# A change to a kernel

A Trainium2 kernel in raw Bass. Each change is traced through the code before it is run; then its result is given, and at the end why.

## The inputs

From the reference program:

~~~python
D_MODEL = 1024
BATCH = 1
SEQ = 1024
DEPTH = 2
N_EVEN = (DEPTH + 1) // 2
N_ODD = DEPTH // 2
NORM_EPS = 1e-6
A_HEADS = 4
A_DK = 128
A_DV = 128
A_WIDTH = A_HEADS * A_DK
A_CHUNK = 32
B_HEADS = 4
B_HD = 128
B_WIDTH = B_HEADS * B_HD
B_DILATIONS = ((128, 1), (512, 4), (2048, 16))
ROPE_THETA = 10000.0
IN_AB_WIDTH = 4 * A_WIDTH + 3 * B_WIDTH
MIX_WIDTH = A_WIDTH + B_WIDTH
C_GROUP = 16
C_GROUPS = D_MODEL // C_GROUP
C_STATE = 64
C_CHUNK = 128
C_MIN_NEG_RE = -1e-4
MEM_LEN = 256
X_HEADS = 4
X_HD = D_MODEL // X_HEADS
D_FF = -(-8 * D_MODEL // (3 * 256)) * 256
kernel_name = "hybrid_hgrn2_dilated_s5_block"
_drawn_inputs = setup_inputs
def setup_inputs(seed: int = 0) -> dict:
    key = jax.random.key(seed)
    ks = jax.random.split(key, 24)
    f32 = jnp.float32
    nrm = lambda k, shape, scale: jax.random.normal(k, shape, f32) * scale
    return {
        "x": nrm(ks[0], (BATCH, SEQ, D_MODEL), 1.0),
        "mem": nrm(ks[1], (BATCH, MEM_LEN, D_MODEL), 1.0),
        "norm_w": 1.0 + nrm(ks[2], (DEPTH, 6, D_MODEL), 0.05),
        "mem_norm_w": 1.0 + nrm(ks[3], (DEPTH, D_MODEL), 0.05),
        "ab_w_in": nrm(ks[4], (N_EVEN, D_MODEL, IN_AB_WIDTH), D_MODEL ** -0.5),
        "ab_w_out": nrm(ks[5], (N_EVEN, MIX_WIDTH, D_MODEL), MIX_WIDTH ** -0.5),
        "hgrn_lb_logits": nrm(ks[6], (DEPTH + 1, A_WIDTH), 0.1),
        "hgrn_out_norm_w": 1.0 + nrm(ks[7], (N_EVEN, A_WIDTH), 0.05),
        "s5_lambda_re": -0.5 + nrm(ks[8], (N_ODD, C_GROUPS, C_STATE), 0.01),
        "s5_lambda_im": np.pi * jnp.arange(C_STATE, dtype=f32) + nrm(ks[9], (N_ODD, C_GROUPS, C_STATE), 0.01),
        "s5_log_dt": jax.random.uniform(ks[10], (N_ODD, C_GROUPS), f32, math.log(1e-3), math.log(1e-1)),
        "s5_b_re": nrm(ks[11], (N_ODD, C_GROUPS, C_STATE, C_GROUP), (2 * C_GROUP) ** -0.5),
        "s5_b_im": nrm(ks[12], (N_ODD, C_GROUPS, C_STATE, C_GROUP), (2 * C_GROUP) ** -0.5),
        "s5_c_re": nrm(ks[13], (N_ODD, C_GROUPS, C_GROUP, C_STATE), 2.0 ** -0.5),
        "s5_c_im": nrm(ks[14], (N_ODD, C_GROUPS, C_GROUP, C_STATE), 2.0 ** -0.5),
        "s5_d": nrm(ks[15], (N_ODD, D_MODEL), 1.0),
        "s5_w_glu": nrm(ks[16], (N_ODD, D_MODEL, 2 * D_MODEL), D_MODEL ** -0.5),
        "xattn_wq": nrm(ks[17], (DEPTH, D_MODEL, D_MODEL), D_MODEL ** -0.5),
        "xattn_wkv": nrm(ks[18], (DEPTH, D_MODEL, 2 * D_MODEL), D_MODEL ** -0.5),
        "xattn_wo": nrm(ks[19], (DEPTH, D_MODEL, D_MODEL), D_MODEL ** -0.5),
        "ffn_w_in": nrm(ks[20], (DEPTH, D_MODEL, 2 * D_FF), D_MODEL ** -0.5),
        "ffn_w_out": nrm(ks[21], (DEPTH, D_FF, D_MODEL), D_FF ** -0.5),
    }
def setup_inputs(seed=0):
    import zlib
    import numpy as np
    out = dict(_drawn_inputs(seed))
    spreads = {}
    factors = {}
    for name, (base, spread) in spreads.items():
        noise = np.random.default_rng([zlib.crc32(name.encode()), seed]).standard_normal(out[name].shape)
        drawn = base * np.exp(spread * noise) if base else spread * noise
        out[name] = __import__('jax').numpy.asarray(drawn.astype(out[name].dtype))
    for name, factor in factors.items():
        out[name] = (out[name] * factor).astype(out[name].dtype)
    return out
~~~

## The kernel

This version passes the check below. Parts that the changes do not touch are left out, as marked.

~~~python
from contextlib import ExitStack, contextmanager
import concourse.bass as bass
import numpy as np
from concourse import mybir
F32 = mybir.dt.float32
F32R = mybir.dt.float32r
ALU = mybir.AluOpType
ACT = mybir.ActivationFunctionType
AX = mybir.AxisListType.X
ds = bass.ds
P = 128
D = 1024
L = 1024
LAYERS = 2
KT = D // P
HALF = 512
MEM = 256
# ... lines 18 to 20 left out
HEADS = 4
# ... lines 22 to 25 left out
X_SCALE = 256 ** -0.5
# ... lines 27 to 57 left out
class Counts:
# ... lines 59 to 63 left out
    def at(self, name, k=1):
        return self.c[name].next(k)
    def skip(self, name, k=1):
        self.c[name].next(k)
    @contextmanager
    def repeat(self, n, **per):
        with self.eng.Fori(0, n) as i:
            for name, c in self.c.items():
                c.i, c.per, c.base = i, per.get(name, 0), c.n
            yield i
            for name, c in self.c.items():
                assert c.n - c.base == c.per, (name, c.n - c.base, c.per)
                c.i, c.n = None, c.base + c.per * n
def program(nc, t):
    with ExitStack() as ctx:
        def place(name, shape, dt, at):
            return nc.alloc_sbuf_tensor_at(name, shape, dt, offset=BASE + at)
        BASE = (nc.sbuf_base + 31) // 32 * 32
        KB = 1024
# ... lines 83 to 85 left out
        h_hi = place("h_hi", [P, KT, L], F32R, 32 * KB)
        h_lo = place("h_lo", [P, KT, L], F32R, 64 * KB)
# ... lines 88 to 91 left out
        rstd = place("rstd", [P, L], F32, 152 * KB)
        acc = place("acc", [P, L], F32, 156 * KB)
        ident = place("ident", [P, P], F32, 160 * KB)
        ones = place("ones", [P, P], F32, 160 * KB + 512)
# ... lines 96 to 101 stand in the diff
        tmp = place("tmp", [P, 2, L], F32, A0)
        zq = place("zq", [P, L], F32, 0)
        zf = place("zf", [P, L], F32, 4 * KB)
# ... lines 105 to 117 left out
        first = place("first", [P, L], F32, A0 + 32 * KB)
# ... lines 119 to 145 left out
        m_sq = place("m_sq", [P, KT, MEM], F32, 96 * KB)
# ... lines 147 to 169 left out
        sc1 = place("sc1", [P, 2, GR], F32, A0 + 41 * KB + 768)
        sc2 = place("sc2", [P, 2, GR], F32, A0 + 41 * KB + 1280)
        bank = [ctx.enter_context(nc.psum_tensor(f"bank{i}", [P, 1024], F32)) for i in range(4)]
# ... lines 173 to 179 stand in the diff
                 "o_root o_done rope_done s5_in s5_exp s5_mag s5_abs s5_trig s5_made s5_kept  x_sent ops_in ops_out0 ops_out1 x_back u_done u_out u_in wt_in0 wt_in1 wr_done dr_done m1_full m1a_out m1b_out x_full x_out pw_in d_in0 d_in1 k_full k_out t_in yt_full yt_out scan_done y2_full y2_out y_sent yT_in g_in g_done sg_done glu_done m_hi_done m_ready silu_done hid_done hid_hi_done hid_ready")
        sems = {n: ctx.enter_context(nc.semaphore(n)) for n in names.split()}
        s = type("Sems", (), sems)
        block = ctx.enter_context(nc.Block())
        def nw(layer, which, k):
            c = NW + (layer * 6 + which) * KT + k
# ... lines 186 to 190 left out
        def w_view(name, layer=0):
# ... lines 192 to 197 left out
        def _(sp):
# ... lines 199 to 201 left out
            sp.dma_start(ident[:], con[:, C_ID:C_ID + P]).then_inc(s.par_in, 16)
# ... lines 203 to 205 left out
            def load(parity, dst, src):
                sp.wait_ge(s.w_ready, w.at("w_ready"))
                sp.dma_start(dst, src).then_inc((s.w_load0, s.w_load1)[parity], 16)
# ... lines 209 to 215 stand in the diff
            sp.dma_start(cosr[:], con[:, C_COS:C_COS + L]).then_inc(s.con_in, 16)
            sp.dma_start(sinr[:], con[:, C_SIN:C_SIN + L]).then_inc(s.con_in, 16)
            sp.dma_start(logc[:], con[:, C_LOGC:C_LOGC + L]).then_inc(s.con_in, 16)
            sp.dma_start(first[:], con[:, C_FIRST:C_FIRST + L]).then_inc(s.con_in, 16)
            sp.dma_start(causal[:], con[:, C_CAUSAL:C_CAUSAL + P]).then_inc(s.con_in, 16)
            sp.dma_start(blk[:], con[:, C_BLK:C_BLK + 4]).then_inc(s.con_in, 16)
            with w.repeat(HEADS, w_ready=8) as h:
                for j in range(7):
                    columns(j % 2, win, h * P + j * AW)
                w.skip("w_ready")
# ... lines 226 to 229 left out
            for layer in range(LAYERS):
# ... lines 231 to 242 left out
                def up(c):
                    for j in range(2):
                        columns(0, wi, c * (2 * P) + j * P)
                        columns(1, wi, c * (2 * P) + (DFF + j * P))
# ... lines 247 to 318 left out
                with w.repeat(KT - 1, w_ready=2) as i:
                    for j in range(2):
                        columns(j, wg, i * P + (P + j * D))
            sp.wait_ge(s.x_done, w.at("x_done", KT * (2 * LAYERS + LAYERS)))
# ... lines 323 to 325 left out
        def _(act):
            w = Counts(act, sems)
            A = nc.scalar.activation
            def split(parity):
# ... lines 330 to 344 stand in the diff
                        prenorm(layer, which, k)
                    if s5:
# ... lines 347 to 353 stand in the diff
            def out_projection():
                with w.repeat(KT // 2, product=2, w_used=2, w_load0=16, w_load1=16, sq_free=2) as i:
                    for j in range(2):
                        act.wait_ge(s.w_used, w.at("product"))
                        act.wait_ge(s.sq_free, w.at("sq_free"))
                        A(sq[:, j], lin[j][:], ACT.Square).then_inc(s.sq_done, 1)
                        A(y[:, ds(i * 2 + j, 1)].rearrange("p k t -> p (k t)"), lin[j][:],
                          ACT.Copy).then_inc(s.lin_free, 1)
                        split(j)
                w.skip("lin_out", KT)
            act.wait_ge(s.setup, w.at("setup"))
            act.wait_ge(s.par_in, w.at("par_in", 32))
            act.wait_ge(s.mem_in, w.at("mem_in", 16))
            A(m_sq[:], m_raw[:], ACT.Square).then_inc(s.sq_done, 1)
            act.wait_ge(s.sq_done, w.at("sq_done"))
# ... lines 369 to 376 stand in the diff
            A(sv[:, 0], sp_in[:, 2], ACT.Exp).then_inc(s.s5_exp, 1)
            act.wait_ge(s.s5_mag, w.at("s5_mag"))
# ... lines 379 to 382 left out
            A(sv[:, 6], sv[:, 4], ACT.Sin, scale=-1.0, bias=eps[:, 1:2]).then_inc(s.s5_trig, 1)
            split(0)
            split(1)
            with w.repeat(HEADS, product=8, w_used=8, w_load0=64, w_load1=48, lin_out=7, f_sig=1, f_kept=1, b_scan=1,
                          q_dec=1, b_left=1, vt_full=1, s_max=8, t_full=8, ao_full=8, bo_full=8,
                          ao_out=8, o_stat=1) as h:
# ... lines 389 to 392 left out
                act.wait_ge(s.lin_free, w.at("lin_out", 2))
                A(zf[:], zf[:], ACT.Exp, scale=-1.0).then_inc(s.f_exp, 1)
# ... lines 395 to 398 left out
                A(gk[:], zf[:], ACT.Copy, scale=-1.0, bias=1.0).then_inc(s.f_kept, 1)
# ... lines 400 to 402 left out
                A(zf[:], gb[:], ACT.Exp, scale=-1.0).then_inc(s.b_neg, 1)
                act.wait_ge(s.w_used, w.at("product"))
                split(1)
                act.wait_ge(s.q_dec, w.at("q_dec"))
                act.wait_ge(s.b_left, w.at("b_left"))
                A(ge[:], ge[:], ACT.Exp).then_inc(s.b_left_exp, 1)
                act.wait_ge(s.lin_free, w.at("lin_out", 2))
                A(gb[:], zg[:], ACT.Exp, scale=-1.0).then_inc(s.g_exp, 1)
# ... lines 411 to 417 left out
                def a_out(T):
                    act.wait_ge(s.ao_full, w.at("ao_full"))
                    A(zi[:, T * P:(T + 1) * P], lin[1][:, 0:P], ACT.Copy).then_inc(s.ao_out, 1)
                def b_out(T):
                    act.wait_ge(s.bo_full, w.at("bo_full"))
                    A(y[:, ds(h + HEADS, 1), T * P:(T + 1) * P].rearrange("p k t -> p (k t)"),
                      lin[1][:, HALF:HALF + P], ACT.Copy).then_inc(s.bo_out, 1)
                act.wait_ge(s.vt_full, w.at("vt_full"))
                A(vtok_b[:].rearrange("p k d -> p (k d)"), wide[1][:], ACT.Copy).then_inc(s.vt_out, 1)
                for T in range(KT):
                    W = (T + 1) * P
                    act.wait_ge(s.s_max, w.at("s_max"))
                    A(prob[:, T % 2, 0:W], prob[:, T % 2, 0:W], ACT.Exp, bias=stat[:, T % 2, 1:2], scale=B_SCALE,
                      accum_out=stat[:, T % 2, 2:3]).then_inc(s.p_exp, 1)
# ... lines 432 to 435 left out
                    A(probT[:, 0:T + 1].rearrange("p k q -> p (k q)"), wide[1][:, 0:W], ACT.Copy).then_inc(s.t_out, 1)
                a_out(KT - 1)
                b_out(KT - 1)
                act.wait_ge(s.ao_out, w.at("ao_out", 8))
                A(ge[:], zi[:], ACT.Square).then_inc(s.o_sq, 1)
                act.wait_ge(s.o_stat, w.at("o_stat"))
                A(gb[:], wide[0][:], ACT.Sqrt, bias=eps[:, 0:1], scale=1.0 / P).then_inc(s.o_root, 1)
            act.wait_ge(s.o_done, w.at("o_done", HEADS))
            act.dma_start(x[:], xv_d).then_inc(s.x_in, 16)
            act.wait_ge(s.bo_out, w.at("bo_out", KT * HEADS))
# ... lines 446 to 448 left out
            for layer in range(LAYERS):
# ... lines 450 to 454 left out
                with w.repeat(HEADS, product=6, w_used=6, w_load0=48, w_load1=48, vt_full=1, s_max=4, t_full=4,
# ... lines 456 to 461 left out
                    def softmax(p):
                        act.wait_ge(s.s_max, w.at("s_max"))
                        for i in range(2):
                            c = (p % 2) * HALF + i * MEM
                            ins = A(xp[:, p % 2, i], wide[0][:, c:c + MEM], ACT.Exp, bias=xstat[:, p % 2, 1, i:i + 1],
                                    scale=X_SCALE, accum_out=xstat[:, p % 2, 2, i:i + 1])
# ... lines 468 to 492 left out
                def up(c):
                    for j in range(2):
                        act.wait_ge(s.w_used, w.at("product"))
                        split(0)
                        act.wait_ge(s.lin_free, w.at("lin_out"))
                        A(f_act[:], gate[:], ACT.Silu).then_inc(s.silu_done, 1)
                        act.wait_ge(s.w_used, w.at("product"))
                        w.skip("lin_out")
                        split(1)
                        act.wait_ge(s.hid_done, w.at("hid_done"))
                        A(hid_hi[:, 2 * (c % 2) + j], f_act[:], ACT.Copy).then_inc(s.hid_hi_done, 1)
                def down(c, last):
                    for j in range(2):
# ... lines 506 to 508 left out
                        if c == FC - 1:
                            for n in range(4 * j, 4 * j + 4):
                                act.wait_ge(s.out_free, w.at("sum_out"))
                                act.wait_ge(s.sq_free, w.at("sq_free"))
                                A(sq[:, n % 2], y[:, n], ACT.Square).then_inc(s.sq_done, 1)
# ... lines 514 to 527 left out
                with w.repeat(KT, m1_full=2):
                    act.wait_ge(s.m1_full, w.at("m1_full"))
                    src = lin[0][:].rearrange("p (g c) -> p g c", g=8)
                    A(m1[:, 0, 0], src, ACT.Copy)
                    A(m1[:, 1, 0].rearrange("p g (h c) -> p g h c", h=2),
                      src.rearrange("p g (h c) -> p g h c", h=2)[:, :, ::-1], ACT.Copy).then_inc(s.m1a_out, 1)
                    w.skip("m1_full")
                act.wait_ge(s.x_out, w.at("x_taken", KT))
                A(kpad[:, :, 0:7 * GC], ident[0:16, 0:112].unsqueeze(1).to_broadcast([16, 8, 112]), ACT.Copy,
                  scale=0.0)
# ... lines 538 to 545 left out
                def toeplitz(b, k):
                    act.wait_ge(s.yt_full, w.at("yt_full"))
                    A(ub[:, :, ds(k * 8, 8)].rearrange("p t g j -> p t (g j)"),
                      wide[b][:].rearrange("p (t c) -> p t c", t=2), ACT.Copy).then_inc(s.yt_out, 1)
# ... lines 550 to 557 left out
                for k in range(KT):
# ... lines 559 to 561 left out
                    A(h_hi[:, k], y[:, k], ACT.Copy).then_inc(s.hi_done, 1)
                with w.repeat(KT // 2, product=4, w_used=4, w_load0=32, w_load1=32, glu_done=2, sq_free=2) as i:
                    for b in range(2):
# ... lines 565 to 567 left out
                        A(sg[:], lin[1][:], ACT.Sigmoid).then_inc(s.sg_done, 1)
                        split(1)
                        act.wait_ge(s.glu_done, w.at("glu_done"))
                        act.wait_ge(s.sq_free, w.at("sq_free"))
                        A(sq[:, b], y[:, ds(i * 2 + b, 1)].rearrange("p k t -> p (k t)"),
                          ACT.Square).then_inc(s.sq_done, 1)
                w.skip("lin_out", 2 * KT)
                boundary(1, 2)
        @block.vector
        def _(dve):
            w = Counts(dve, sems)
            V = nc.vector
            def step(ins):
                ins.then_inc(s.v_step, 1)
                dve.wait_ge(s.v_step, w.at("v_step"))
            def split(parity):
# ... lines 584 to 593 stand in the diff
                    V.tensor_tensor(h_lo[:, k], src[:, k], h_hi[:, k].bitcast(F32), ALU.subtract).then_inc(s.h_ready, 1)
                else:
                    V.scalar_tensor_tensor(h_lo[:, k], src[:, k], scale, h_hi[:, k].bitcast(F32), ALU.mult,
                                           ALU.subtract).then_inc(s.h_ready, 1)
# ... lines 598 to 606 stand in the diff
                    V.scalar_tensor_tensor(xk_, tk, nw(layer, post, k), xk_, ALU.mult,
                                           ALU.add).then_inc(s.x_done, 1)
                    if pre is not None and k:
                        low(x, k - 1, nw(nlayer, pre, k - 1))
# ... lines 611 to 617 stand in the diff
            def out_projection():
                with w.repeat(KT // 2, w_hi_done=2):
                    for j in range(2):
                        split(j)
                w.skip("lin_out", KT)
                w.skip("product", KT)
            V.memset(ones[:], 1.0)
            V.memset(eps[:, 1:2], float(np.pi / 2))
            V.memset(eps[:, 0:1], EPS).then_inc(s.setup, 1)
            dve.wait_ge(s.par_in, w.at("par_in", 32))
            lg = par[:, LBL:LBL + 3 * HEADS]
            step(V.tensor_tensor(lbt[:, 0:4], lg[:, 0:4], lg[:, 4:8], ALU.max))
            step(V.tensor_tensor(lbt[:, 0:4], lbt[:, 0:4], lg[:, 8:12], ALU.max))
            V.tensor_tensor(lbt[:, 4:16].rearrange("p (r h) -> p r h", r=3), lg.rearrange("p (r h) -> p r h", r=3),
                            lbt[:, 0:4].unsqueeze(1).to_broadcast([P, 3, 4]), ALU.subtract).then_inc(s.lb_max, 1)
# ... lines 633 to 640 stand in the diff
            step(V.reciprocal(lbt[:, 20:24], lbt[:, 16:20]))
            step(V.tensor_tensor(hp[:, :, 0], lbt[:, 4:8], lbt[:, 20:24], ALU.mult))
            step(V.tensor_scalar(hp[:, :, 1], hp[:, :, 0], -1.0, 1.0, ALU.mult, ALU.add))
            step(V.tensor_copy(hp[:, :, 2], par[:, ONW:ONW + HEADS]))
# ... lines 645 to 679 left out
            with w.repeat(HEADS, product=8, w_hi_done=7, v_step=9 + 4 * KT, f_exp=1, f_log=1, b_exp=1, g_exp=1, a1_full=8,
# ... lines 681 to 683 left out
                V.tensor_tensor(zq[:], lin[0][:], rstd[:], ALU.mult).then_inc(s.lin_free, 1)
                split(0)
                dve.wait_ge(s.w_used, w.at("product"))
                V.tensor_tensor(zf[:], lin[1][:], rstd[:], ALU.mult).then_inc(s.lin_free, 1)
# ... lines 688 to 693 left out
                V.tensor_tensor(zi[:], lin[0][:], rstd[:], ALU.mult).then_inc(s.lin_free, 1)
                split(0)
                dve.wait_ge(s.f_log, w.at("f_log"))
                V.tensor_tensor_scan(gb[:], first[:], ge[:], 0.0, ALU.mult, ALU.add).then_inc(s.b_scan, 1)
                dve.wait_ge(s.b_exp, w.at("b_exp"))
                V.tensor_copy(dec[:], ge[:].rearrange("p (c t) -> p c t", t=CH)[:, :, CH - 1])
                V.tensor_tensor(zq[:], zq[:], ge[:], ALU.mult).then_inc(s.q_dec, 1)
                dve.wait_ge(s.w_used, w.at("product"))
                V.tensor_tensor(zg[:], lin[1][:], rstd[:], ALU.mult).then_inc(s.lin_free, 1)
# ... lines 703 to 726 left out
                for T in range(KT):
                    W = (T + 1) * P
# ... lines 729 to 764 left out
            for layer in range(LAYERS):
# ... lines 766 to 770 left out
                with w.repeat(HEADS, product=6, w_hi_done=6, s_full=4, p_exp=4, v_step=4):
                    for j in range(6):
                        dve.wait_ge(s.w_used, w.at("product"))
                        if j < 2:
                            V.tensor_tensor(xq[:, j], lin[j][:], rstd[:], ALU.mult).then_inc(s.lin_free, 1)
                        else:
                            V.tensor_tensor((xk, xv)[j // 4][:, j % 2], lin[j % 2][:, 0:MEM], rstd_m[:],
                                            ALU.mult).then_inc(s.lin_free, 1)
                        split(j % 2)
                    def largest(p):
# ... lines 781 to 784 left out
                        V.tensor_scalar(xstat[:, p % 2, 1], xstat[:, p % 2, 0], -X_SCALE, None,
                                        ALU.mult).then_inc(s.s_max, 1)
                    largest(0)
                    largest(1)
                    for p in range(4):
                        dve.wait_ge(s.p_exp, w.at("p_exp"))
                        V.reciprocal(xstat[:, p % 2, 3], xstat[:, p % 2, 2]).then_inc(s.p_sum, 1)
# ... lines 792 to 794 left out
                dve.wait_ge(s.bo_out, w.at("bo_out", 4 * HEADS))
# ... lines 796 to 798 left out
                def up(c):
                    for j in range(2):
                        dve.wait_ge(s.w_used, w.at("product"))
                        V.tensor_tensor(gate[:], lin[0][:], rstd[:], ALU.mult).then_inc(s.lin_free, 1)
                        w.skip("lin_out")
                        split(0)
                        dve.wait_ge(s.w_used, w.at("product"))
                        dve.wait_ge(s.silu_done, w.at("silu_done"))
                        V.tensor_tensor(gate[:], lin[1][:], rstd[:], ALU.mult).then_inc(s.lin_free, 1)
                        dve.wait_ge(s.lin_free, w.at("lin_out"))
                        V.tensor_tensor(f_act[:], f_act[:], gate[:], ALU.mult).then_inc(s.hid_done, 1)
                        split(1)
                        dve.wait_ge(s.hid_hi_done, w.at("hid_hi_done"))
                        V.tensor_tensor(hid_lo[:, 2 * (c % 2) + j], f_act[:], hid_hi[:, 2 * (c % 2) + j].bitcast(F32),
                                        ALU.subtract).then_inc(s.hid_ready, 1)
                def down(c, last):
                    for j in range(2):
                        for n in range(4 * j, 4 * j + 4):
# ... lines 817 to 820 left out
                            V.tensor_tensor(y[:, n], y[:, n], wide[n % 2][:], ALU.add).then_inc(s.out_free, 1)
# ... lines 822 to 824 left out
                up(0)
                with w.repeat(FC // 2, product=12, w_hi_done=12, out_full=12, silu_done=4, hid_hi_done=4, lin_out=8):
                    up(1)
                    down(0, False)
                    up(0)
                    down(1, False)
                down(FC - 1, layer == LAYERS - 1)
                if layer == 0:
                    dve.wait_ge(s.x_back, w.at("x_back", 16))
# ... lines 834 to 840 stand in the diff
                                           ALU.mult).then_inc(s.u_done, 1)
                with w.repeat(KT // 2, m1_full=4, x_full=2) as i:
                    for b in range(2):
                        dve.wait_ge(s.m1_full, w.at("m1_full", 2))
                        src = lin[1][:].rearrange("p (g c) -> p g c", g=8)
                        V.tensor_copy(m1[:, 0, 1], src)
                        V.tensor_copy(m1[:, 1, 1].rearrange("p g (h c) -> p g h c", h=2),
                                      src.rearrange("p g (h c) -> p g h c", h=2)[:, :, ::-1]).then_inc(s.m1b_out, 1)
                        dve.wait_ge(s.x_full, w.at("x_full"))
                        V.tensor_copy(hs[:, :, ds(i * 16 + 8 * b, 8)].rearrange("p o g j -> p o (g j)"),
                                      wide[b][:].rearrange("p (o c) -> p o c", o=2)).then_inc(s.x_out, 1)
# ... lines 852 to 881 left out
                with w.repeat(KT // 2, w_hi_done=4, sg_done=2, glu_done=2, product=4) as i:
                    for b in range(2):
# ... lines 884 to 890 left out
                        dve.sem_inc(s.lin_free, 2)
                        split(1)
                w.skip("lin_out", 2 * KT)
                boundary(1, 1, 1, 2, blocked=True)
        @block.gpsimd
        def _(pool):
            w = Counts(pool, sems)
            G = nc.gpsimd
            def sum_squares():
                for k in range(KT):
                    pool.wait_ge(s.sq_done, w.at("sq_done"))
                    if k == 0:
                        G.tensor_copy(acc[:], sq[:, 0]).then_inc(s.sq_free, 1)
                    else:
# ... lines 905 to 912 stand in the diff
            def operators():
                pool.wait_ge(s.h_ready, w.at("h_ready", 5 * KT))
# ... lines 915 to 920 left out
                def wide_(ap):
                    return ap.unsqueeze(2).to_broadcast([P, GR, GC])
# ... lines 923 to 929 left out
                def one(src, dst, dram, at, b, advance=True):
# ... lines 931 to 941 left out
                    pool.dma_start(dram[ds(at, 1)].rearrange("a p c -> p (a c)"),
                                   dst[b][:].rearrange("p g c -> p (g c)")).then_inc((s.ops_out0, s.ops_out1)[b], 16)
# ... lines 944 to 957 left out
                for b in range(2):
                    step(G.tensor_tensor(o_src[b][:], o_src[b][:], wide_(sgn[:, 1:2].to_broadcast([P, GR])), ALU.mult))
# ... lines 960 to 962 left out
                with w.repeat(SB // 2 - 1, g_step=6, ops_out0=16, ops_out1=16) as i:
# ... lines 964 to 967 left out
                one(o_src, o_dst, t["dd_d"], SB, 0, advance=False)
                pool.dma_start(t["pw_d"], pw[:]).then_inc(s.ops_out1, 16)
# ... lines 970 to 977 stand in the diff
                pool.wait_ge(s.q_dec, w.at("q_dec"))
                b3 = gb[:].rearrange("p (c t) -> p c t", t=CH)
                G.tensor_tensor(ge[:].rearrange("p (c t) -> p c t", t=CH), b3[:, :, CH - 1:CH].to_broadcast([P, NCH, CH]),
                                b3, ALU.subtract).then_inc(s.b_left, 1)
                pool.wait_ge(s.b_left_exp, w.at("b_left_exp"))
                G.tensor_tensor(gk[:], gk[:], ge[:], ALU.mult).then_inc(s.k_end, 1)
                for T in range(KT):
                    W = (T + 1) * P
                    pool.wait_ge(s.p_sum, w.at("p_sum"))
                    G.tensor_tensor(prob[:, T % 2, 0:W], prob[:, T % 2, 0:W],
                                    stat[:, T % 2, 3:4].to_broadcast([P, W]), ALU.mult).then_inc(s.p_ready, 1)
# ... lines 989 to 995 stand in the diff
                        G.tensor_tensor(xp[:, p % 2], xp[:, p % 2], xstat[:, p % 2, 3].unsqueeze(2).to_broadcast([P, 2, MEM]),
# ... lines 997 to 1010 stand in the diff
                                               src.rearrange("p n (g c) -> p n g c", c=GC),
                                               one4, ALU.mult)
                    with w.repeat(KT // 2, wt_in0=16, wt_in1=16, m1_full=4):
# ... lines 1014 to 1023 left out
                    with w.repeat(KT // 2 - 1, d_in0=16, d_in1=16, y2_full=2):
                        for b in range(2):
                            pool.wait_ge(s.y2_full, w.at("y2_full"))
# ... lines 1027 to 1033 stand in the diff
            MM = nc.tensor.matmul
            for sem in (s.w_used, s.w_ready, s.lin_free, s.out_free, s.sq_free, s.x_out, s.y2_out):
                pe.sem_inc(sem, 2)
            def passes(out, w_h, w_l, a_h, a_l, first, last, spans):
                for n, (a, b) in enumerate(((w_h, a_h), (w_h, a_l), (w_l, a_h))):
                    for lo_, hi_ in spans:
# ... lines 1040 to 1074 stand in the diff
                pe.wait_ge(s.k_inv, w.at("k_inv"))
                pe.wait_ge(s.k_end, w.at("k_end"))
                pe.wait_ge(s.rope_done, w.at("rope_done", 2))
                def a_tile(T):
                    c = slice(T * P, (T + 1) * P)
                    MM(lin[0][:, 0:P], zf[:, c], zq[:, c], start=True, stop=True)
                    nc.tensor.transpose(lin[0][:, P:2 * P], zi[:, c], ident[:])
                    nc.tensor.transpose(lin[0][:, 2 * P:3 * P], gk[:, c], ident[:]).then_inc(s.a1_full, 1)
                def b_scores(T):
                    if T:
                        pe.wait_ge(s.s_max, w.at("s_max"))
                    W = (T + 1) * P
                    for lo_ in range(0, W, HALF):
                        hi_ = min(W, lo_ + HALF)
                        ins = MM(wide[0][:, lo_:hi_], bq[:, T * P:(T + 1) * P], bk[:, lo_:hi_], start=True, stop=True)
                    ins.then_inc(s.s_full, 1)
                def a_output(T):
                    pe.wait_ge(s.st_done, w.at("st_done"))
                    if T:
                        pe.wait_ge(s.ao_out, w.at("ao_out"))
# ... lines 1095 to 1100 left out
                def b_output(T):
                    pe.wait_ge(s.t_out, w.at("t_out"))
                    if T:
                        pe.wait_ge(s.bo_out, w.at("bo_out"))
# ... lines 1105 to 1107 left out
                for T in range(KT):
# ... lines 1109 to 1117 left out
                    pe.wait_ge(s.a1_out, w.at("a1_out"))
                    MM(lin[0][:, HALF:L], ktok[:], vblk.rearrange("p c v -> p (c v)"), start=True,
                       stop=True).then_inc(s.ctr_full, 1)
                    pe.wait_ge(s.p_ready, w.at("p_ready"))
                    if T == 0:
                        pe.wait_ge(s.vt_out, w.at("vt_out"))
                    for k in range(T + 1):
                        ins = nc.tensor.transpose(wide[1][:, k * P:(k + 1) * P], prob[:, T % 2, k * P:(k + 1) * P], ident[:])
# ... lines 1126 to 1128 left out
                pe.wait_ge(s.s_max, w.at("s_max"))
                pe.wait_ge(s.o_sq, w.at("o_sq"))
                for lo_, hi_ in TOK:
                    ins = MM(wide[0][:, lo_:hi_], ones[:], ge[:, lo_:hi_], start=True, stop=True)
                ins.then_inc(s.o_stat, 1)
# ... lines 1134 to 1149 stand in the diff
                    for k in range(2):
                        for j in range(2):
                            c = (2 * k + j) * P
                            ins = nc.tensor.transpose(wide[0][:, c:c + P], xv[:, j, k * P:(k + 1) * P], ident[:])
                    ins.then_inc(s.vt_full, 1)
                    pe.wait_ge(s.vt_out, w.at("vt_out"))
                    def scores(p):
                        if p >= 2:
                            pe.wait_ge(s.p_exp, w.at("p_exp"))
# ... lines 1159 to 1163 left out
                    def transposes(p):
                        pe.wait_ge(s.p_ready, w.at("p_ready"))
# ... lines 1166 to 1170 left out
                    def output(half):
                        pe.wait_ge(s.t_out, w.at("t_out", 2))
# ... lines 1173 to 1182 left out
                    output(0)
                    transposes(2)
                    transposes(3)
# ... lines 1186 to 1198 stand in the diff
                        pe.wait_ge(s.w_ready, w.at("w_split"))
                        for n in range(4):
                            pe.wait_ge(s.out_free, w.at("out_free"))
                            for k in range(2):
                                m = n * P
                                t_ = 2 * (c % 2) + k
# ... lines 1205 to 1211 stand in the diff
                    up()
                    down(1)
# ... lines 1214 to 1223 stand in the diff
                    for b in range(2):
                        pe.wait_ge(s.wr_done, w.at("wr_done"))
                        for t2 in range(2):
                            for g in range(8):
                                ins = nc.tensor.transpose(lin[t2][:, g * P:(g + 1) * P],
                                                          wr[:, g, 8 * t2:8 * t2 + 8].rearrange("p n c -> p (n c)"), ident[:])
# ... lines 1230 to 1272 left out
                with w.repeat(KT // 2, dr_done=2, y2_out=2) as i:
                    for b in range(2):
                        pe.wait_ge(s.dr_done, w.at("dr_done"))
                        pe.wait_ge(s.y2_out, w.at("y2_out"))
                        for t2 in range(2):
                            for g in range(8):
                                c = t2 * HALF + g * NB
                                ins = MM(wide[b][:, c + 1:c + NB], dr[b][:, g, 8 * t2:8 * t2 + 8].rearrange("p n c -> p (n c)"),
# ... lines 1281 to 1293 stand in the diff
    c[:, C_ID:C_ID + P] = np.eye(P)
    i = np.arange(P)
    c[:, C_CAUSAL:C_CAUSAL + P] = (i[:, None] // CH == i[None] // CH) & (i[:, None] <= i[None])
# ... lines 1297 to 1337 left out
~~~

## The check

Each version is built for the chip and then run in the instruction-level simulator with its race detector on. The run must end, and the outputs must be finite and agree with the reference within bounds. A version can fail by a data race, a semaphore race, a deadlock, NaN or inf, wrong values, a read of memory that it has not written, or a refusal by the build. The simulator fills memory that was never written with NaN and refuses most reads of bytes that still belong to an earlier tile.

## Change 1, to the kernel above

~~~diff
--- before.py
+++ after.py
@@ -96,6 +96,7 @@
         par = place("par", [P, NPAR], F32, 161 * KB)
         eps = place("eps", [P, 2], F32, 161 * KB + 640)
         lbt = place("lbt", [P, 8 * HEADS], F32, 161 * KB + 704)
+        root8 = place("root8", [P, KT], F32, 161 * KB + 832)
         rstd_m = place("rstd_m", [P, MEM], F32, 162 * KB)
         A0 = 163 * KB
         sq = place("sq", [P, 2, L], F32, A0 + 32 * KB)
@@ -173,7 +174,7 @@
         lin = bank[0:2]
         wide = bank[2:4]
         names = ("par_in x_in con_in mem_in out_done w_load0 w_load1 w_hi_done w_ready w_used lin_free out_full "
-                 "out_free setup lb_max lb_exp sq_done sq_free acc_done stat_full sqrt_done rstd_done x_done hi_done "
+                 "out_free setup lb_max lb_exp sq_done sq_free stat_full sqrt_done diag_done spread_full tmp_done rstd_m_done rstd_done x_done hi_done "
                  "h_ready v_step g_step f_exp f_sig f_kept f_log b_scan b_exp q_dec b_neg y_zero "
                  "k_inv b_left b_left_exp k_end g_exp a1_full a1_out ctr_full st_done ao_full "
                  "ao_out s_full s_max p_exp p_sum p_ready t_full t_out bo_full bo_out vt_full vt_out o_sq o_stat "
@@ -209,7 +210,7 @@
             def columns(parity, src, n0):
                 load(parity, col8(w_raw, parity), src[:, :, ds(n0, P)])
             win = w_view("ab_w_in")
-            sp.wait_ge(s.rstd_done, w.at("rstd_done", 2))
+            sp.wait_ge(s.rstd_done, w.at("rstd_done"))
             sp.wait_ge(s.s5_made, w.at("s5_made"))
             sp.dma_start(t["pc_d"], sv[:, 8:12]).then_inc(s.s5_kept, 16)
             sp.wait_ge(s.s5_kept, 16)
@@ -330,15 +331,23 @@
                 act.wait_ge((s.w_load0, s.w_load1)[parity], w.at(f"w_load{parity}", 16))
                 act.wait_ge(s.w_used, w.at("w_used"))
                 A(w_hi[:, parity], w_raw[:, parity], ACT.Copy).then_inc(s.w_hi_done, 1)
-            def root(dst, src, n):
-                act.wait_ge(s.stat_full, w.at("stat_full"))
-                A(dst, src, ACT.Sqrt, bias=eps[:, 0:1], scale=1.0 / n).then_inc(s.sqrt_done, 1)
+            def factor(pre):
+                if pre:
+                    act.wait_ge(s.sq_free, w.at("acc_sum", KT))
+                else:
+                    act.wait_ge(s.stat_full, w.at("stat_full"))
+                    w.skip("acc_sum", KT)
+                A(root8[:], wide[1][:, 0:KT], ACT.Sqrt, bias=eps[:, 0:1], scale=1.0 / D).then_inc(s.sqrt_done, 1)
+                for lo_, hi_ in ((0, HALF), (HALF, L)):
+                    act.wait_ge(s.spread_full, w.at("spread_full"))
+                    ins = A(rstd[:, lo_:hi_], wide[0][:, lo_:hi_], ACT.Copy)
+                ins.then_inc(s.rstd_done, 1)
             def prenorm(layer, which, k):
                 A(h_hi[:, k], x[:, k], ACT.Copy, scale=nw(layer, which, k)).then_inc(s.hi_done, 1)
                 act.wait_ge(s.sq_free, w.at("sq_free"))
                 A(sq[:, k % 2], x[:, k], ACT.Square).then_inc(s.sq_done, 1)
             def boundary(layer, which, s5=False):
-                root(rstd[:], wide[0][:], D)
+                factor(False)
                 for k in range(KT):
                     act.wait_ge(s.x_done, w.at("x_done"))
                     if which is not None:
@@ -347,7 +356,7 @@
                         act.wait_ge(s.sq_free, w.at("sq_free"))
                         A(sq[:, k % 2], x[:, k], ACT.Square).then_inc(s.sq_done, 1)
                 if which is not None or s5:
-                    root(rstd[:], wide[0][:], D)
+                    factor(True)
             def split_y():
                 for k in range(KT):
                     A(h_hi[:, k], y[:, k], ACT.Copy).then_inc(s.hi_done, 1)
@@ -369,8 +378,9 @@
             act.wait_ge(s.x_in, w.at("x_in", 16))
             for k in range(KT):
                 prenorm(0, 0, k)
-            root(rstd_m[:], wide[1][:, 0:MEM], D)
-            root(rstd[:], wide[0][:], D)
+            act.wait_ge(s.stat_full, w.at("stat_full"))
+            A(rstd_m[:], lin[1][:, 0:MEM], ACT.Sqrt, bias=eps[:, 0:1], scale=1.0 / D).then_inc(s.sqrt_done, 1)
+            factor(True)
             act.wait_ge(s.lb_max, w.at("lb_max"))
             A(lbt[:, 4:16], lbt[:, 4:16], ACT.Exp).then_inc(s.lb_exp, 1)
             act.wait_ge(s.s5_in, w.at("s5_in", 32))
@@ -584,10 +594,13 @@
                 dve.wait_ge(s.w_hi_done, w.at("w_hi_done"))
                 V.tensor_tensor(w_lo[:, parity], w_raw[:, parity], w_hi[:, parity].bitcast(F32),
                                 ALU.subtract).then_inc(s.w_ready, 1)
-            def factor(dst):
+            def factor():
                 dve.wait_ge(s.sqrt_done, w.at("sqrt_done"))
-                V.reciprocal(dst, dst).then_inc(s.rstd_done, 1)
-                dve.wait_ge(s.rstd_done, w.at("rstd_done"))
+                step(V.reciprocal(root8[:], root8[:]))
+                for a in (0, 4):
+                    V.tensor_tensor(acc[:, a * P:(a + 4) * P].rearrange("p (t n) -> p t n", n=P),
+                                    ident[:].unsqueeze(1).to_broadcast([P, 4, P]),
+                                    root8[:, a:a + 4].unsqueeze(2).to_broadcast([P, 4, P]), ALU.mult).then_inc(s.diag_done, 1)
             def low(src, k, scale=None):
                 dve.wait_ge(s.hi_done, w.at("hi_done"))
                 if scale is None:
@@ -598,9 +611,10 @@
             def natural(ap):
                 return ap.rearrange("p (s j) -> p j s", s=SB)
             def boundary(layer, post, nlayer, pre, blocked=False):
-                factor(rstd[:])
+                factor()
+                w.skip("rstd_done")
                 for k in range(KT):
-                    step(V.tensor_tensor(tmp[:, k % 2], y[:, k], rstd[:], ALU.mult))
+                    dve.wait_ge(s.tmp_done, w.at("tmp_done"))
                     xk_, tk = x[:, k], tmp[:, k % 2]
                     if blocked:
                         xk_, tk = xk_.rearrange("p (j s) -> p j s", s=SB), natural(tk)
@@ -611,7 +625,8 @@
                 w.skip("x_done", KT)
                 if pre is not None:
                     low(x, KT - 1, nw(nlayer, pre, KT - 1))
-                    factor(rstd[:])
+                    factor()
+                    dve.wait_ge(s.rstd_done, w.at("rstd_done"))
             def split_y():
                 for k in range(KT):
                     low(y, k)
@@ -633,8 +648,11 @@
             dve.wait_ge(s.x_in, w.at("x_in", 16))
             for k in range(KT):
                 low(x, k, nw(0, 0, k))
-            factor(rstd_m[:])
-            factor(rstd[:])
+            dve.wait_ge(s.sqrt_done, w.at("sqrt_done"))
+            V.reciprocal(rstd_m[:], rstd_m[:]).then_inc(s.rstd_m_done, 1)
+            dve.wait_ge(s.rstd_m_done, w.at("rstd_m_done"))
+            factor()
+            dve.wait_ge(s.rstd_done, w.at("rstd_done"))
             dve.wait_ge(s.lb_exp, w.at("lb_exp"))
             step(V.tensor_tensor(lbt[:, 16:20], lbt[:, 4:8], lbt[:, 8:12], ALU.add))
             step(V.tensor_tensor(lbt[:, 16:20], lbt[:, 16:20], lbt[:, 12:16], ALU.add))
@@ -834,7 +852,8 @@
                 boundary(layer, 5, None, None)
                 if layer == LAYERS - 1:
                     continue
-                factor(rstd[:])
+                factor()
+                dve.wait_ge(s.rstd_done, w.at("rstd_done"))
                 for k in range(KT):
                     V.scalar_tensor_tensor(natural(y[:, k]), x[:, k].rearrange("p (j s) -> p j s", s=SB), nw(1, 0, k),
                                            rstd[:].rearrange("p (j s) -> p j s", s=SB), ALU.mult,
@@ -905,8 +924,16 @@
                         G.tensor_tensor(acc[:], acc[:], sq[:, k % 2], ALU.add).then_inc(s.sq_free, 1)
                     pool.wait_ge(s.sq_free, w.at("acc_sum"))
             def boundary(pre=True):
+                pool.wait_ge(s.rstd_done, w.at("rstd_done"))
+                for k in range(KT):
+                    if k >= 2:
+                        pool.wait_ge(s.x_done, w.at("x_done"))
+                    G.tensor_tensor(tmp[:, k % 2], y[:, k], rstd[:], ALU.mult).then_inc(s.tmp_done, 1)
+                pool.wait_ge(s.x_done, w.at("x_done", 2))
                 if pre:
-                    sum_squares()
+                    w.skip("rstd_done")
+                    w.skip("sq_done", KT)
+                    w.skip("acc_sum", KT)
             def step(ins):
                 ins.then_inc(s.g_step, 1)
                 pool.wait_ge(s.g_step, w.at("g_step"))
@@ -970,8 +997,9 @@
                 pool.wait_ge(s.ops_out0, w.at("ops_out0", 16))
                 pool.wait_ge(s.ops_out1, w.at("ops_out1", 32))
                 pool.dma_start(x[:], t["x_d"].rearrange("(k p) t -> p k t", p=P)).then_inc(s.x_back, 16)
-            pool.wait_ge(s.sq_done, w.at("sq_done"))
-            sum_squares()
+            w.skip("sq_done", 1 + KT)
+            w.skip("acc_sum", KT)
+            w.skip("rstd_done")
             with w.repeat(HEADS, b_neg=1, q_dec=1, b_left_exp=1, p_sum=8):
                 pool.wait_ge(s.b_neg, w.at("b_neg"))
                 G.tensor_tensor(zf[:], zf[:], gk[:], ALU.mult).then_inc(s.k_inv, 1)
@@ -989,7 +1017,6 @@
             sum_squares()
             boundary()
             for layer in range(LAYERS):
-                w.skip("x_done", KT)
                 with w.repeat(HEADS, p_sum=4):
                     for p in range(4):
                         pool.wait_ge(s.p_sum, w.at("p_sum"))
@@ -997,14 +1024,12 @@
                                         ALU.mult).then_inc(s.p_ready, 1)
                 sum_squares()
                 boundary()
-                pool.wait_ge(s.x_done, w.at("x_done", KT))
                 G.memset(y[:], 0.0).then_inc(s.y_zero, 1)
                 if layer == 0:
                     operators()
                 sum_squares()
+                boundary(pre=layer + 1 < LAYERS)
                 if layer + 1 < LAYERS:
-                    pool.wait_ge(s.x_done, w.at("x_done", KT))
-                    sum_squares()
                     one4 = ones[:, 0:1].unsqueeze(2).unsqueeze(3).to_broadcast([P, SB, 8, GC])
                     def by_group(dst, src):
                         return G.tensor_tensor(dst[:].rearrange("p g n c -> p n g c"),
@@ -1027,7 +1052,7 @@
                             pool.wait_ge((s.d_in0, s.d_in1)[b], w.at(f"d_in{b}", 16))
                             by_group(dr[b], dt_[b][:, 1:]).then_inc(s.dr_done, 1)
                     sum_squares()
-                    sum_squares()
+                    boundary()
         @block.tensor
         def _(pe):
             w = Counts(pe, sems)
@@ -1040,35 +1065,61 @@
                         ins = MM(out[:, lo_:hi_], a, b[:, lo_:hi_], start=first and n == 0, stop=last and n == 2)
                 return ins
             TOK = ((0, HALF), (HALF, L))
-            def linear(parity, a_h, a_l, spans=TOK, used=1):
+            def linear(parity, a_h, a_l, spans=TOK, used=1, ahead=None):
                 pe.wait_ge(s.w_ready, w.at("w_split"))
                 pe.wait_ge(s.lin_free, w.at("lin_free"))
                 for k in range(KT):
+                    if ahead:
+                        ahead(k)
                     ins = passes(lin[parity], col8(w_hi, parity)[:, k], col8(w_lo, parity)[:, k], a_h[:, k], a_l[:, k],
                                  k == 0, k == KT - 1, spans)
                 ins.then_inc(s.w_used, used)
-            def sum_features():
+            def token_sums(src, first, last):
+                for T in range(KT):
+                    ins = MM(wide[1][:, T:T + 1], src[:, T * P:(T + 1) * P], ones[:, 0:1], start=first and T == 0,
+                             stop=last and T == KT - 1)
+                return ins
+            def spread():
+                for lo_, hi_ in TOK:
+                    pe.wait_ge(s.diag_done, w.at("diag_done"))
+                    MM(wide[0][:, lo_:hi_], ones[:], acc[:, lo_:hi_], start=True, stop=True).then_inc(s.spread_full, 1)
+            def post_norm():
                 pe.wait_ge(s.sq_free, w.at("acc_sum", KT))
-                for lo_, hi_ in TOK:
-                    ins = MM(wide[0][:, lo_:hi_], ones[:], acc[:, lo_:hi_], start=True, stop=True)
-                ins.then_inc(s.stat_full, 1)
+                token_sums(acc, True, True).then_inc(s.stat_full, 1)
+                w.skip("sq_done", KT)
+                spread()
+            def pre_sums(k):
+                pe.wait_ge(s.sq_done, w.at("sq_done"))
+                token_sums(sq[:, k % 2], k == 0, k == KT - 1).then_inc(s.sq_free, 1)
+                w.skip("acc_sum")
+            def arriving(k):
+                pe.wait_ge(s.h_ready, w.at("h_ready"))
+            def arriving_normed(k):
+                pre_sums(k)
+                arriving(k)
+            def spread_midway(k):
+                if k == KT // 2:
+                    spread()
+            def first_pair():
+                linear(0, h_hi, h_lo, ahead=arriving_normed)
+                linear(1, h_hi, h_lo, ahead=spread_midway)
             def out_projection():
-                pe.wait_ge(s.h_ready, w.at("h_ready", KT))
-                with w.repeat(KT // 2, w_split=2, lin_free=2):
+                linear(0, h_hi, h_lo, ahead=arriving)
+                linear(1, h_hi, h_lo)
+                with w.repeat(KT // 2 - 1, w_split=2, lin_free=2):
                     for j in range(2):
                         linear(j, h_hi, h_lo)
                 w.skip("lin_out", KT)
-                sum_features()
+                post_norm()
             pe.wait_ge(s.sq_done, w.at("sq_done"))
             for k in range(KT):
-                ins = MM(wide[1][:, 0:MEM], ones[:], m_sq[:, k], start=k == 0, stop=k == KT - 1)
+                ins = MM(lin[1][:, 0:MEM], ones[:], m_sq[:, k], start=k == 0, stop=k == KT - 1)
             ins.then_inc(s.stat_full, 1)
             pe.wait_ge(s.par_in, w.at("par_in", 32))
-            sum_features()
-            pe.wait_ge(s.h_ready, w.at("h_ready", KT))
-            with w.repeat(HEADS, w_split=8, lin_free=7, lin_out=7, q_dec=1, k_inv=1, k_end=1, rope_done=2, vt_out=1,
-                          a1_out=8, s_max=8, st_done=8, ao_out=8, bo_out=8, t_out=8, p_ready=8, o_sq=1, o_root=0):
-                for j in range(7):
+            def mixer_turn(first):
+                if first:
+                    first_pair()
+                for j in range(2 if first else 0, 7):
                     linear(j % 2, h_hi, h_lo, used=2 if j == 6 else 1)
                 pe.wait_ge(s.lin_free, w.at("lin_out", 7))
                 pe.wait_ge(s.q_dec, w.at("q_dec"))
@@ -1134,16 +1185,21 @@
                 w.skip("w_split")
                 pe.wait_ge(s.ao_out, w.at("ao_out"))
                 pe.wait_ge(s.bo_out, w.at("bo_out"))
+            mixer_turn(True)
+            with w.repeat(HEADS - 1, w_split=8, lin_free=7, lin_out=7, q_dec=1, k_inv=1, k_end=1, rope_done=2, vt_out=1,
+                          a1_out=8, s_max=8, st_done=8, ao_out=8, bo_out=8, t_out=8, p_ready=8, o_sq=1, o_root=0):
+                mixer_turn(False)
             out_projection()
-            sum_features()
             for layer in range(LAYERS):
-                pe.wait_ge(s.h_ready, w.at("h_ready", KT))
-                with w.repeat(HEADS, w_split=6, lin_free=6, lin_out=6, vt_out=1, p_exp=4, p_ready=4, t_out=4, bo_out=4):
+                def attention_turn(first):
+                    if first:
+                        first_pair()
                     for j in range(6):
                         if j == 2:
                             pe.wait_ge(s.m_ready, KT * (layer + 1))
                         if j < 2:
-                            linear(j, h_hi, h_lo)
+                            if not first:
+                                linear(j, h_hi, h_lo)
                         else:
                             linear(j % 2, m_hi, m_lo, ((0, MEM),))
                     pe.wait_ge(s.lin_free, w.at("lin_out", 6))
@@ -1186,13 +1242,17 @@
                     output(1)
                     pe.wait_ge(s.p_exp, w.at("p_exp", 2))
                     pe.wait_ge(s.bo_out, w.at("bo_out", 4))
+                attention_turn(True)
+                with w.repeat(HEADS - 1, w_split=6, lin_free=6, lin_out=6, vt_out=1, p_exp=4, p_ready=4, t_out=4, bo_out=4):
+                    attention_turn(False)
                 out_projection()
-                sum_features()
-                pe.wait_ge(s.h_ready, w.at("h_ready", KT))
-                def up():
-                    for j in range(2):
-                        linear(0, h_hi, h_lo)
-                        linear(1, h_hi, h_lo)
+                def up(first=False):
+                    for j in range(2):
+                        if first and j == 0:
+                            first_pair()
+                        else:
+                            linear(0, h_hi, h_lo)
+                            linear(1, h_hi, h_lo)
                 def down(c):
                     pe.wait_ge(s.hid_ready, w.at("hid_ready", 2))
                     for j in range(2):
@@ -1205,7 +1265,7 @@
                                 ins = passes(wide[n % 2], col2(w_hi, j)[:, k, m:m + P], col2(w_lo, j)[:, k, m:m + P],
                                              hid_hi[:, t_], hid_lo[:, t_], k == 0, k == 1, TOK)
                             ins.then_inc(s.w_used if n == 3 else s.out_full, 1)
-                up()
+                up(first=True)
                 with w.repeat(FC // 2, w_split=12, lin_free=8, hid_ready=4, out_free=16):
                     up()
                     down(0)
@@ -1214,10 +1274,12 @@
                 down(FC - 1)
                 w.skip("lin_out", 2 * FT)
                 w.skip("sum_out", FC * KT)
-                sum_features()
+                post_norm()
                 if layer == LAYERS - 1:
                     continue
-                sum_features()
+                for k in range(KT):
+                    pre_sums(k)
+                spread()
                 def u_dyn(t2, g):
                     return ub[:, t2, ds(g, 1)].rearrange("p g j -> p (g j)")
                 with w.repeat(KT // 2, wr_done=2, m1a_out=2, m1b_out=2, x_out=2) as i:
@@ -1281,13 +1343,13 @@
                                          hs[:, 0, ds(i * 16 + (8 * b + g), 1), 0:NB - 1].rearrange("p g j -> p (g j)"),
                                          start=True, stop=True)
                         ins.then_inc(s.y2_full, 1)
-                pe.wait_ge(s.h_ready, w.at("h_ready", KT))
-                with w.repeat(KT, w_split=2, lin_free=2):
+                linear(0, h_hi, h_lo, ahead=arriving)
+                linear(1, h_hi, h_lo)
+                with w.repeat(KT - 1, w_split=2, lin_free=2):
                     for j in range(2):
                         linear(j, h_hi, h_lo)
                 w.skip("lin_out", 2 * KT)
-                sum_features()
-                sum_features()
+                post_norm()
 _IN = ("ab_w_in", "ab_w_out", "s5_w_glu", "xattn_wq", "xattn_wkv", "xattn_wo", "ffn_w_in", "ffn_w_out")
 def constants():
     c = np.zeros((P, NCON), np.float32)
~~~

### Trace

1. Hunks in order.
 - `root8` [P,8] F32 is placed at 161 KB+832.
 - The semaphore list loses `acc_done` and gains `diag_done`, `spread_full`, `tmp_done`, `rstd_m_done`.
 - SP waits for one `rstd_done` instead of two.
 - ACT `root` becomes `factor(pre)`: Sqrt of `wide[1][:, 0:8]` into `root8`, then two Copies of `wide[0]` into `rstd`, incrementing `rstd_done`.
 - The ACT prologue takes `rstd_m` from `lin[1]`, then calls `factor(True)`.
 - DVE `factor()` inverts `root8` and builds two diagonal halves in `acc`. Its boundary waits for `tmp_done`.
 - Pool multiplies y by `rstd` into `tmp` and skips the pre-norm sums.
 - PE gets `token_sums` (`wide[1]`), `spread` (`wide[0]`), `post_norm`, `pre_sums`, and `first_pair`, which puts the sums and the spread inside two `linear` calls. First turns are peeled out of the mixer and attention loops.

2. Space for `root8`. `lbt` holds 8*4*4 = 128 bytes from 704, ending at 832. `root8` takes 32 bytes, to 864, and `rstd_m` begins at 1024. No overlap.

3. Do the column writes in `wide[1]` accumulate properly? `start=first and T == 0` sets the flag only on column 0 of k=0. The Trainium skill's PSUM page says this flag clears the written bits of the whole 2 KiB bank over the quadrants, and that a later unflagged matmul overwrites where bits are clear. Columns 1 to 7 thus overwrite at k=0, and k=1..7 add. `linear` writes `lin`, which lies in other banks. The eight sums come out right.

4. Is `acc` reused safely? In the post norm, PE reads `acc`, `stat_full` releases ACT, `sqrt_done` releases DVE, and only then does DVE write the diagonal. PE reads it after `diag_done`. Pool's next write of `acc` follows a `sq_done` from ACT, which has already waited for `spread_full`. That chain orders it.

5. `sq_free` now has two incrementing engines, Pool and PE. Can a wait be met by the wrong one? `post_norm` waits for all of Pool's increments before PE goes on to `pre_sums`. ACT's `factor(True)` waits for all eight of PE's before a later Square can feed Pool. The two series stay separate.

6. Startup on PE. After the memory sums in `lin[1]`, PE waits for `par_in` and enters `mixer_turn(True)`, whose first act is `first_pair()`: `linear(0, h_hi, h_lo, ahead=arriving_normed)`. `linear` opens with `pe.wait_ge(s.w_ready, w.at("w_split"))`, and `ahead(k)` is called only afterwards. `pe.sem_inc(sem, 2)` puts `w_ready` at 2 to let SP load ahead. The starting value of `w_split` is in left-out lines. The wait guards reads of `w_hi` and `w_lo`, so in a version that passes the first wait must mean the first split, `w_ready` = 3. PE thus needs one DVE weight split before it runs any `pre_sums`.

7. What must happen before that first split? On ACT, `w_hi` is written by `split`. The prologue shows `prenorm(0, 0, k)` for eight k, then the `stat_full` wait for `rstd_m`, then `factor(True)`, the `lb_exp` and s5 activations, and only then `split(0)` and `split(1)`. So the first ACT split comes after `factor(True)`.

8. Can ACT reach the split without PE? `prenorm` waits for `sq_free` before each Square. `sq_free` starts at 2 and is raised in this phase only by PE's `pre_sums`, because Pool now does `w.skip("sq_done", 1 + KT)` where it formerly ran `sum_squares()`. k=0 and k=1 proceed; at k=2 the wait needs a third increment, so with the two slots of `sq` ACT stops there. Even if that wait were passed, `factor(True)` requires `act.wait_ge(s.sq_free, w.at("acc_sum", KT))`, which means all eight increments from PE.

9. Does SP offer another route? Before any weight is loaded, SP runs `sp.wait_ge(s.rstd_done, w.at("rstd_done"))`, then the s5 wait and the constant loads, then `columns(j % 2, win, ...)` in the head loop. `load` is defined just above that wait, with no call of `columns` before it. `rstd_done` comes only from ACT's `factor`, after `spread_full`. For this first norm, `spread()` is called from `spread_midway` at k=4 of `linear(1)`, which needs the second weight tile. So the first raw weights wait for a factor whose spread lies behind matmuls on those weights.

10. Could the wait on SP be met by another source? The old DVE increments of `rstd_done` in `factor(dst)` are deleted, and `rstd_m` now uses `rstd_m_done`. Only ACT's `ins.then_inc(s.rstd_done, 1)` remains. DVE too has `dve.wait_ge(s.rstd_done, ...)` before the head loop, and it stalls earlier, in `low`, for the third `hi_done`-fed tile and for `sqrt_done`. The cycle is closed: PE waits for `w_ready`; DVE and ACT must split; SP must load; SP waits for `rstd_done`; ACT waits for PE's `sq_free` and `spread_full`.

11. Was the removed code free of this? Formerly PE ran `sum_features()` in the prologue, before `linear`, on sums that Pool formed without weights. That independence is what the peeled `first_pair` removes here. For later boundaries the case differs: the preceding loop's weight splits run two products ahead, so tiles are already split when `first_pair` begins. The s5 boundary calls `pre_sums` and `spread()` bare, outside `linear`. The fault is at startup only.

12. Does anything fail sooner? Up to the stall PE has only summed `m_sq` into `lin[1]`, and ACT has written two `sq` slots and `h_hi` tiles. Every such read follows a wait (`mem_in`, `sq_done`, `x_in`). The one-column matmul and the Pool multiply of SBUF tensors show no illegal operand. `tmp`, `rstd` and the second Pool boundary are never reached.

13. Weighing. The startup cycle is certain on every schedule and precedes any value reaching an output. The forecast is a hang: PE at its first `w_ready` wait, ACT at `sq_free` for the third Square, SP at `rstd_done`.

Verdict before the run: it deadlocks (chance of passing: 3 in 100).

### Result

The version deadlocked.

~~~text
DeadlockException: Deadlock detected!
simulate(): machine quiescent with 26 timeline(s) still parked — deadlock:
  core 0 I-150: parked on SemWait { wait: SyncWait { sync_type: semaphore, id: 124, ant_name: Some("rstd_done"), wait_mode: sem_ge_imm, wait_value: Some(1), wait_reg: None }, receive_overhead_ns: 0 }
  core 0 I-2435: parked on SemWait { wait: SyncWait { sync_type: semaphore, id: 126, ant_name: Some("hi_done"), wait_mode: sem_ge_imm, wait_value: Some(4), wait_reg: None }, receive_overhead_ns: 7 }
  core 0 I-4244: parked on SemWait { wait: SyncWait { sync_type: semaphore, id: 137, ant_name: Some("b_neg"), wait_mode: sem_ge_reg, wait_value: None, wait_reg: Some("Pool_tmp_4241") }, receive_overhead_ns: 35 }
[cut]
~~~

## Trying a fix

Steps 6 to 10 found this cycle: SP's I-150 is parked at `rstd_done` 1. The `hi_done` 4 of I-2435 makes step 10's DVE stop the fourth tile. The message is cut. The startup sums and spread must precede PE's first weight wait; loading earlier might overwrite prologue data.

~~~diff
--- before.py
+++ after.py
@@ -1119,5 +1119,6 @@
             def mixer_turn(first):
                 if first:
-                    first_pair()
+                    linear(0, h_hi, h_lo, ahead=arriving)
+                    linear(1, h_hi, h_lo)
                 for j in range(2 if first else 0, 7):
                     linear(j % 2, h_hi, h_lo, used=2 if j == 6 else 1)
@@ -1186,4 +1187,7 @@
                 pe.wait_ge(s.ao_out, w.at("ao_out"))
                 pe.wait_ge(s.bo_out, w.at("bo_out"))
+            for k in range(KT):
+                pre_sums(k)
+            spread()
             mixer_turn(True)
             with w.repeat(HEADS - 1, w_split=8, lin_free=7, lin_out=7, q_dec=1, k_inv=1, k_end=1, rope_done=2, vt_out=1,
~~~

PE frees the `sq` slots and spreads the factor without weights, so `rstd_done` releases SP. The eight `sq_done` and `h_ready` counts and two `diag_done` counts are each still consumed once, and `lin[1]` is rewritten only after ACT has read it. The later `first_pair` calls, the shared `sq_free` and the Pool multiply now run for the first time. They trace cleanly, but left-out lines could hide another fault. Chance of passing: 77 in 100.

The patched version failed with a data race.

~~~text
RaceCondition: Single-core race (core 0)
WRITE(pc_117) without proper synchronization with prior op READ(x_49) which is Activation instruction #432, but this WRITE is only synchronized with Activation instructions through #431. The current op is SDMA packets on SWDGE queue 0 (qPoolDynamic) engines 0,1,2,3,4,5,6,7,8,9,10,11,12,13,14,15 (#1 on engine 0).
Prior Instruction I-1507 : ACT Activation wait:S[sq_free]>=40 out=[dt.float32@sq_65_set+1024:[[2048, 128], [1, 1024]]] in=[dt.float32@x_49_set+7168:[[8192, 128], [1, 1024]], 0, 1, 0] func=ActivationFunctionType.Square  update:S[sq_done]++1
Current Instruction I-4394 :  PL DMACopy wait:S[x_sent]>=16 out=[dt.float32@pc_117_set:[[256, 128], [1, 256]]] in=[dt.float32@pc_d_set:[[256, 128], [1, 256]]] queue=qPoolDynamic mode=Copy oob_is_err=True cce_op=AluOpType.bypass single_packet=False ant_dge_precooked=False  update:S[ops_in]+=16
~~~

### A second try, on top of the first

The first fault is gone: this fault, which the deadlock hid, lies far past startup. ACT's I-1507 squares `x[7]` (offset 7168). Its wait value 40 fits the 40th Square: eight each for the startup, the mixer's output, attention's pre-norm, attention's output and the feed-forward pre-norm. Pool's I-4394 then loads `pc`, likely over `x`. `operators` waits for `h_ready` 5 * KT, which follows ACT's Copy of `x[7]` (likely #431) but not the Square after it. The old `sum_squares()` in Pool's boundary ordered that Square; change 1 put skips there. Waiting for `sq_done` would order only ACT. Waiting for PE's eight `sq_free` increments orders both the Squares and PE's new reads of `sq`, and in the boundary it also covers the s5 and attention pre-norms, where the same skips stand.

~~~diff
--- before.py
+++ after.py
@@ -934,5 +934,5 @@
                     w.skip("rstd_done")
                     w.skip("sq_done", KT)
-                    w.skip("acc_sum", KT)
+                    pool.wait_ge(s.sq_free, w.at("acc_sum", KT))
             def step(ins):
                 ins.then_inc(s.g_step, 1)
~~~

Each PE increment of `sq_free` follows its `sq_done` wait, so Pool's wait comes after the Square of `x[7]` and PE's read of it. The count advances by eight as before, and Pool makes the next increments itself. PE's sums need nothing later from Pool, so no cycle arises. The risk is another reused buffer in left-out lines, chiefly in the s5 part, which this run had not reached. Chance of passing: 77 in 100.

The patched version passed the check.

The passing run confirms both repairs together in the simulator; the last patched version was not run on a chip. The patch cures the race by restoring Pool's order after the pre-norm Squares. It makes Pool wait for PE's sums at every pre-norm boundary, also before the `memset` of `y`, though the race reported is only at the load of `pc`; one wait in `operators` before the load of `pc` is another place to mend, and whether the other boundaries need theirs was not tested. The first try also gave up the startup overlap of `pre_sums` and `spread()` with `linear`.

## Why change 1 failed

Two rules decide the case, and both come from the code. A producer must not wait for work that its own consumer does only behind a wait for what that producer has still to deliver: the original kept to it because Pool freed `sq` in `sum_squares()` and PE ran `sum_features()` before any `linear`. These are plain semaphore waits between engines, so a chip would hang too.

The second rule is that a write over reused bytes must be ordered after every earlier read of them. A wait that follows one instruction of an engine says nothing of that engine's next one. `h_ready` descends from ACT's Copy through `hi_done`, and `prenorm` issues the Square after that. Before the change, Pool's own `sq_done` waits in the pre-norm sums supplied the missing order. Moving the sums to PE took that order away together with the work.

The trace in hindsight. Steps 6 to 10 decided the deadlock, and their cause is the real one. Step 10 is false where DVE stalls "for the third `hi_done`-fed tile": `hi_done` rises before the `sq_free` wait, so three arrive and DVE waits for the fourth. Nor does DVE stall for `sqrt_done`, as step 10 adds: that wait stands after the loop of `low`, which DVE never leaves.

Step 6 infers the first `w_split` value, which is set in left-out lines; its argument that the wait must mean a real split is sound. The patched version keeps `first_pair` at the attention and `up` boundaries, which bears out step 11 for the deadlock. Its closing words, "The fault is at startup only", are false of the change as a whole: the first repaired run raced past startup, at Pool's load of `pc`.

The trace follows what Pool's skipped sums did for `acc` and `sq_free`, but not what their waits ordered for Pool's later work. Steps 3, 4 and 5 stand in code that passed.

To carry over. When a computation is moved inside a call that first waits for a loaded tile, check whether the engine that loads that tile waits, directly or through others, for the moved computation, above all at the first use, when nothing has been loaded ahead. When the computation also leaves an engine, check which later writes of that engine relied on the waits that went with it.
